# A change to a kernel

A Trainium2 kernel in raw Bass. Each change is traced through the code before it is run; then its result is given, and at the end why.

## The inputs

From the reference program:

~~~python
D_MODEL = 1024
BATCH = 1
SEQ = 1024
DEPTH = 2
DEC_BATCH = 8
DEC_SEQ = 4
PAST_LEN = 1024
PAGE_SIZE = 128
MIX_WIDTH = D_MODEL
HEAD_DIM = 64
RET_HEADS = 4
RET_V = MIX_WIDTH // 4 // RET_HEADS
RET_QK = RET_V // 2
RET_THETA = 10000.0
HG_HEADS = 4
HG_V = MIX_WIDTH // 4 // HG_HEADS
HG_K = HG_V
SWA_HD = HEAD_DIM
SWA_HEADS = (MIX_WIDTH // 2) // SWA_HD
SWA_KV = 2
SWA_GROUP = SWA_HEADS // SWA_KV
WINDOW = 128
SWA_BUF = WINDOW
ROT_DIM = SWA_HD // 4
ROPE_THETA = 500000.0
CHUNK = 128
D_FF = 4 * D_MODEL
ALPHA = (2.0 * DEPTH) ** 0.25
BETA = (8.0 * DEPTH) ** -0.25
LN_EPS = 1e-5
RMS_EPS = 1e-6
IN_SPLITS = (RET_HEADS * RET_QK, RET_HEADS * RET_QK, RET_HEADS * RET_V, RET_HEADS * RET_V,
             HG_HEADS * HG_K, HG_HEADS * HG_K, HG_HEADS * HG_V, HG_HEADS * HG_V,
             SWA_HEADS * SWA_HD, SWA_KV * SWA_HD, SWA_KV * SWA_HD)
V_PARTS = (2, 6, 10)
IN_COLS = sum(IN_SPLITS)
kernel_name = 'hymba_retention_hgrn2_swa_deepnorm_step'
def setup_inputs(seed: int = 0) -> dict:
    key = jax.random.key(seed)
    ks = jax.random.split(key, 20)
    nrm = jax.random.normal
    col_scale = jnp.concatenate([jnp.full((c,), BETA if i in V_PARTS else 1.0, jnp.float32)
                                 for i, c in enumerate(IN_SPLITS)])
    return {
        'x_prompt': nrm(ks[0], (BATCH, SEQ, D_MODEL), jnp.float32),
        'x_sample': nrm(ks[1], (DEC_BATCH, DEC_SEQ, D_MODEL), jnp.float32),
        'state_ret': 0.5 * nrm(ks[2], (DEPTH, DEC_BATCH, RET_HEADS, RET_QK, RET_V), jnp.float32),
        'state_hgrn': 0.5 * nrm(ks[3], (DEPTH, DEC_BATCH, HG_HEADS, HG_K, HG_V), jnp.float32),
        'cache_swa_k': nrm(ks[4], (DEPTH, DEC_BATCH, SWA_BUF, SWA_KV, SWA_HD), jnp.float32),
        'cache_swa_v': nrm(ks[5], (DEPTH, DEC_BATCH, SWA_BUF, SWA_KV, SWA_HD), jnp.float32),
        'w_in': nrm(ks[6], (DEPTH, D_MODEL, IN_COLS), jnp.float32) * (D_MODEL ** -0.5) * col_scale,
        'w_out': nrm(ks[7], (DEPTH, MIX_WIDTH, D_MODEL), jnp.float32) * (MIX_WIDTH ** -0.5) * BETA,
        'swa_sinks': 0.5 * nrm(ks[8], (DEPTH, SWA_HEADS), jnp.float32),
        'hg_lb_raw': 0.1 * nrm(ks[9], (DEPTH, HG_HEADS * HG_K), jnp.float32),
        'hg_norm_w': 1.0 + 0.1 * nrm(ks[10], (DEPTH, HG_V), jnp.float32),
        'ln_mix_g': 1.0 + 0.1 * nrm(ks[11], (DEPTH, D_MODEL), jnp.float32),
        'ln_mix_b': 0.1 * nrm(ks[12], (DEPTH, D_MODEL), jnp.float32),
        'w_up': nrm(ks[13], (DEPTH, D_MODEL, D_FF), jnp.float32) * (D_MODEL ** -0.5),
        'w_down': nrm(ks[14], (DEPTH, D_FF, D_MODEL), jnp.float32) * (D_FF ** -0.5) * BETA,
        'ln_ffn_g': 1.0 + 0.1 * nrm(ks[15], (DEPTH, D_MODEL), jnp.float32),
        'ln_ffn_b': 0.1 * nrm(ks[16], (DEPTH, D_MODEL), jnp.float32),
    }
def setup_inputs(seed=0):
    import zlib
    import numpy as np
    out = dict(_drawn_inputs(seed))
    spreads = {}
    factors = {'swa_sinks': 125.339, 'hg_norm_w': 3.218}
    for name, (base, spread) in spreads.items():
        noise = np.random.default_rng([zlib.crc32(name.encode()), seed]).standard_normal(out[name].shape)
        drawn = base * np.exp(spread * noise) if base else spread * noise
        out[name] = __import__('jax').numpy.asarray(drawn.astype(out[name].dtype))
    for name, factor in factors.items():
        out[name] = (out[name] * factor).astype(out[name].dtype)
    return out
~~~

## The kernel

This version passes the check below. Parts that the changes do not touch are left out, as marked.

~~~python
from contextlib import ExitStack
from typing import NamedTuple
import numpy as np
import concourse.bass as bass
from concourse import mybir
F32 = mybir.dt.float32
F32R = mybir.dt.float32r
I32 = mybir.dt.int32
F8 = mybir.dt.float8e4
ALU = mybir.AluOpType
ACT = mybir.ActivationFunctionType
AX = mybir.AxisListType.X
P = 128
DM = 1024
KT = DM // P
DEPTH = 2
SEQ = 1024
NB, NL = 8, 4
ROWS_S = NB * NL
TOK = SEQ + ROWS_S
CHUNKS = SEQ // P
# ... lines 22 to 53 left out
LEVEL_ORDER = [4, 5, 6, 0, 1, 2, 3]
# ... lines 55 to 88 left out
    same = (t[None, None, :] // NL == p[:, None, None] // NL) & (t[None, None, :] < ROWS_S)
# ... lines 90 to 120 left out
        self.sem, self.names, self.next = sem, names.split(), 0
    def step(self, name):
        assert self.names[self.next] == name, (self.names[self.next], name)
        self.next = (self.next + 1) % len(self.names)
        return self.sem
    def at(self, name, n):
        return n * len(self.names) + (self.names.index(name) + 2)
# ... lines 128 to 148 left out
LOW_THEN = {0: (3,), 1: (5,), 2: (7,), 3: (8,)}
LOW_AFTER = {}
HIGH_AT = {LATE * (G - 1): G for G in range(2, GROUPS_B)}
# ... lines 152 to 158 stand in the diff
    keys = list(PLACES)
    a = sum(PLACES[k] for k in keys[:keys.index((step, place))])
    b = a + PLACES[step, place]
# ... lines 162 to 164 left out
NPROD = len(PRODUCTS)
# ... lines 166 to 193 left out
def build(nc, A):
    ctx = ExitStack()
    with ctx:
# ... lines 197 to 276 left out
        s_keep, at = place("s_keep", [P, FBLOCKS, 512], F32, u0)
        t_keep, at = place("t_keep", [P, FBLOCKS, WIDTH], F32, at)
# ... lines 279 to 350 left out
        at = D0 + 16384
# ... lines 352 to 421 left out
        s0_r, at = place("s0_r", [P, NB, 64], F32, hb1_at)
        s0_h, at = place("s0_h", [P, 2, NB, 64], F32, at)
        spT, at = place("spT", [P, 2, P], F32, at)
        spN, at = place("spN", [P, 2, P], F32, at)
# ... lines 426 to 430 left out
        qm_r, _ = place("qm_r", [P, 4, NB, ROWS_S], F32, sb.here[0])
        cv = sb("cv", [P, NB, P])
        qm_h, _ = place("qm_h", [P, 2, 2, NB, ROWS_S], F32, sb.here[0])
# ... lines 434 to 436 left out
        parts, _ = place("parts", [P, 512], F32, r_qx_at)
        assert p1 <= mc0 and sb.here[0] <= mc0, (p1, sb.here[0], mc0)
        ps = ctx.enter_context(nc.psum_tensor("ps", [P, 8, 512], F32))
# ... lines 440 to 476 left out
        wo_hi_done = sem("wo_hi_done")
        wo_lo_done = sem("wo_lo_done")
# ... lines 479 to 524 left out
        hd = Steps(sem("heads_dve"), "kt diag a " + " ".join(f"c{i}" for i in LEVEL_ORDER))
# ... lines 526 to 531 left out
        wd = Steps(sem("window_dve"), "h0 h1 h4 h5 nmA skA h2 h3 h6 h7 band nmB skB denA rdenA denB rdenB o")
        wa = Steps(sem("window_act"), "e0 e1 e4 e5 skA e2 e3 e6 e7 skB n0 n1 n4 n5 n2 n3 n6 n7 TA TB0 TB hi")
        sdv = Steps(sem("state_dve"), "r0 r1 r2 r3 h0 h1 h2 h3")
        zp = Steps(sem("layer_pool"), "v")
        dp = Steps(sem("decode_pool"), "zh qh0 qh1 qh2 qh3 zr qr0 qr1 qr2 qr3 kd ks0 ks1")
        dpe = Steps(sem("decode_pe"), "ckT s T w o parts st_r")
        dd = Steps(sem("decode_dve"), "zx x0 x1 s mx m nm sk den rden p0 p1 T o0 o1 r hm h")
        da = Steps(sem("decode_act"), "ck e0 e1 sk T w o0 o1 parts")
# ... lines 540 to 654 left out
        def _(sp):
# ... lines 656 to 879 left out
            def mix(l):
                first, n7 = l * TILES, l * TILES + CHUNKS - 1
# ... lines 882 to 889 left out
                def dense(s, place):
                    late, out = units_at(s, place)
                    for v in late:
                        if v % LATE == LATE - 1 and v // LATE + 2 < GROUPS_B:
                            load_late(l, v // LATE + 2)
                        if v:
                            store_late(l, v - 1)
                    for unit in out:
                        load_wo(l, unit + 2)
# ... lines 899 to 902 left out
                def step(s):
                    if s == 7:
                        last_rows()
                    dense(s, "a1")
                    dense(s, "a2")
                    if s == 4:
                        dense(s, "c")
                        load_wo(l, 0)
                        load_wo(l, 1)
                        store_late(l, UNITS_B - 1)
                        rows_stored(UNITS_B - 1)
                        next_v(5)
                    if s != 3 and s + 2 < TILES:
                        next_h(s + 2)
                    if s == 5:
                        for name, src in (("s_swa_k", "cache_swa_k"), ("s_swa_v", "cache_swa_v")):
                            sp.dma_start(A[name][bass.ds(l, 1), :, 0:WIN - NL, :],
                                         A[src][bass.ds(l, 1), :, NL:WIN, :]).then_inc(cache_out, 16)
                    if s and s != 4 and s + 1 < TILES:
                        next_v(s + 1)
                    if s != 4:
                        for place in "bcde":
                            dense(s, place)
                    if s == 3:
                        rows_stored(LATE_FRONT)
                        next_h(5)
                def last_rows():
# ... lines 930 to 934 left out
                    sp.dma_start(s0_r[:], A["state_ret"][bass.ds(l, 1)].rearrange("l b h k v -> (h k) (l b) v"))\
                      .then_inc(s0_in, 16)
                    for pr in range(2):
                        sp.dma_start(s0_h[:, pr, :, :], A["state_hgrn"][bass.ds(l, 1), :, 2 * pr:2 * pr + 2, :, :]
                                     .rearrange("l b j k v -> (j k) (l b) v")).then_inc(s0_in, 16)
                dense(-1, "p")
                dense(-1, "q")
                for s in range(CHUNKS):
                    step(s)
                sp.wait_ge(wpe.sem, wpe.at("o", l * CHUNKS + (CHUNKS - 1)))
                sp.dma_start(ck[:], A["cache_swa_k"][bass.ds(l, 1)].rearrange("l b s c -> s (l b) c"))\
                  .then_inc(cache_in, 16)
                sp.dma_start(cv[:], A["cache_swa_v"][bass.ds(l, 1)].rearrange("l b s c -> s (l b) c"))\
# ... lines 948 to 953 stand in the diff
                    sp.dma_start(A["p_state_ret"][bass.ds(l, 1), h, :, :],
# ... lines 955 to 961 stand in the diff
                    rows = slice(NL * b, NL * b + NL)
                    sp.dma_start(A["s_swa_k"][bass.ds(l, 1), b, WIN - NL:WIN, :], rot_k[rows, :, :])\
# ... lines 964 to 966 left out
                sp.wait_ge(dd.sem, dd.at("h", l))
                sp.dma_start(A["s_state_ret"][bass.ds(l, 1)].rearrange("l b h k v -> (h k) (l b) v"), s0_r[:])\
                  .then_inc(decode_out, 16)
                for pr in range(2):
                    sp.dma_start(A["s_state_hgrn"][bass.ds(l, 1), :, 2 * pr:2 * pr + 2, :, :]
                                 .rearrange("l b j k v -> (j k) (l b) v"), s0_h[:, pr, :, :]).then_inc(decode_out, 16)
# ... lines 973 to 1096 left out
        def _(pe):
# ... lines 1098 to 1218 left out
            def mix(l):
# ... lines 1220 to 1231 left out
                def front_transposes(c, past):
# ... lines 1233 to 1237 left out
                    if past:
                        pe.wait_ge(sdv.sem, sdv.at("h3", past.w))
# ... lines 1240 to 1243 left out
                def heads_keys(c):
                    pe.wait_ge(gp.sem, gp.at("kst", c.n))
                    if not c.prompt:
                        pe.wait_ge(cd.sem, cd.before(c.n))
                    for j in range(2):
                        last = transpose(ps[:, 5 if c.prompt else 3, j * P:(j + 1) * P], g_ka[:, j, :], P)
                    last.then_inc(mpe.step("kt"), 1)
                def heads_weights(c, f):
                    if not c.prompt:
                        pe.wait_ge(da.sem, da.at("o1", l))
                        pe.wait_ge(dd.sem, dd.at("o1", l))
# ... lines 1255 to 1257 left out
                    for i in LEVEL_ORDER if c.prompt else (1, *DECODE_LEVELS):
                        bank, at = LEVEL_AT[i]
                        if i == 1:
# ... lines 1261 to 1264 left out
                            for pr in range(2):
                                last = nc.tensor.matmul(ps[:, 1, 384 + 2 * pr:386 + 2 * pr], g_p[:, pr, :], cst("sel"),
# ... lines 1267 to 1273 left out
                        if i == 6 and c.prompt:
                            pe.wait_ge(hd.sem, hd.at("kt", c.n))
                        if i == 3:
                            pe.wait_ge(cd.sem, cd.before(c.n))
                        for pr in range(2):
                            last = nc.tensor.matmul(ps[:, bank, at + pr * P:at + (pr + 1) * P], lev_x[:, i, pr, :],
                                                    lev_r[:, i, pr, :, :].rearrange("p a b -> p (a b)"),
                                                    start=True, stop=True)
                    last.then_inc(mpe.step("lev0"), 1)
                def front_scores(c, h, wave):
                    if wave == "A":
                        pe.wait_ge(ga.sem, ga.at("qT", c.n))
                        if h:
                            pe.wait_ge(hd.sem, hd.at("c0", h.n))
# ... lines 1288 to 1298 left out
                def front_ret(c, h):
                    if h:
                        pe.wait_ge(hd.sem, hd.at("c3", h.n))
# ... lines 1302 to 1305 left out
                def decode_keys(c, h):
                    pe.wait_ge(cache_in, (l + 1) * 32)
                    pe.wait_ge(hd.sem, hd.at("c3", h.n))
# ... lines 1309 to 1311 left out
                def decode_scores(c):
                    pe.wait_ge(dd.sem, dd.at("x1", l))
                    pe.wait_ge(da.sem, da.at("ck", l))
# ... lines 1315 to 1322 left out
                    last.then_inc(dpe.step("s"), 1)
                def heads_out(c, f):
                    x, rows = hv[c.p], c.rows
# ... lines 1326 to 1333 stand in the diff
                    else:
                        pe.wait_ge(dp.sem, dp.at("qr3", l))
# ... lines 1336 to 1342 left out
                    for pr in range(2):
                        c0 = 256 + pr * P
                        nc.tensor.matmul(ps[:, 0, c0:c0 + P], g_qe[:, pr, :], st_h[:, pr, :], start=True, stop=False)
                        for j in range(2):
                            at = c0 + 64 * j
                            last = nc.tensor.matmul(ps[0:rows, 0, at:at + 64], hg_a[0:rows, 2 * pr + j, 0:rows],
# ... lines 1349 to 1352 left out
                    pe.wait_ge(hd.sem, hd.at("kt", c.n))
                    if f and f.prompt:
                        pe.wait_ge(ga.sem, ga.at("qT", f.n))
                    elif f:
                        pe.wait_ge(dd.sem, dd.at("x1", l))
                    nc.tensor.matmul(ps[:, 2, 0:256], r_kd[c.p][:, :, :].rearrange("p a b -> p (a b)"),
                                     x[:, RV:RV + 256], start=True, stop=True)
                    for pr in range(2):
                        last = nc.tensor.matmul(ps[:, 2, 256 + pr * P:256 + (pr + 1) * P], g_kt[:, pr, :],
                                                x[:, HI + pr * P:HI + (pr + 1) * P], start=True, stop=True)
# ... lines 1363 to 1382 stand in the diff
                            last = nc.tensor.matmul(ps[d, 4, 64 * b:64 * b + 64], kdm[0:rows, b, d],
                                                    x[0:rows, RV + 64 * h:RV + 64 * h + 64], start=True, stop=True)
                    last.then_inc(dpe.step("st_r"), 1)
                    pe.wait_ge(da.sem, da.at("parts", l))
                    nc.tensor.matmul(ps[0:rows, 0, :], cst("sum4"), parts[:], start=True, stop=False)
# ... lines 1388 to 1396 left out
                def decode_states(c):
                    x, rows = hv[c.p], c.rows
                    pe.wait_ge(dp.sem, dp.at("ks1", l))
                    pe.wait_ge(dd.sem, dd.at("r", l))
                    for pr in range(2):
                        for b in range(NB):
                            for j in range(2):
                                d, at = slice(64 * j, 64 * j + 64), HI + pr * P + 64 * j
                                last = nc.tensor.matmul(ps[d, 4 + pr, 64 * b:64 * b + 64], ksm[0:rows, pr, b, d],
                                                        x[0:rows, at:at + 64], start=True, stop=True)
                    last.then_inc(mpe.step("st"), 1)
                def window_weights(c, h, wave):
# ... lines 1409 to 1411 left out
                    else:
                        pe.wait_ge(rd.sem, rd.at("a", c.n))
                        if h:
                            pe.wait_ge(hd.sem, hd.at("diag", h.n))
# ... lines 1416 to 1421 left out
                def window_out(c):
                    pe.wait_ge(wa.sem, wa.at("TB", c.w))
                    pe.wait_ge(rv.sem, rv.at("v", c.n))
                    for s in range(2):
                        for kv in range(2):
                            d = slice(64 * kv, 64 * kv + 64)
                            last = nc.tensor.matmul(ps[d, 4, :], s_v[:, s, d],
# ... lines 1429 to 1441 stand in the diff
                    for i in range(2):
                        to = slice(P * i, P * i + P)
                        for e in range(4):
                            r = slice(32 * e, 32 * e + 32)
                            nc.tensor.matmul(ps[r, 5, to], spT[:, i, r], cv[:, 4 * i + e, :], start=True, stop=False)
                        for e in range(4):
                            r = slice(32 * e, 32 * e + 32)
# ... lines 1449 to 1454 stand in the diff
                    last.then_inc(dpe.step("o"), 1)
                def heads_transposed(c, f):
                    rows = c.rows
                    pe.wait_ge(md.sem, md.at("rh", c.n))
                    if f and f.prompt:
                        pe.wait_ge(wa.sem, wa.at("TB", f.w))
                    elif f:
                        pe.wait_ge(rd.sem, rd.at("a", f.n))
                    for k in range(4):
                        last = transpose(ps[:, 3, k * P:k * P + rows], cat_h[0:rows, k * P:(k + 1) * P], rows)
                    last.then_inc(cpe.step("T"), 1)
                def dense(step, place):
                    late, out = units_at(step, place)
                    for v in late:
                        late_unit(l, v)
                    for unit in out:
                        out_unit(l, unit, unit, slice(0, 512))
                def mix_step(step):
                    g, f, h = chunk_at(l, step + 1), chunk_at(l, step), chunk_at(l, step - 1)
# ... lines 1474 to 1480 stand in the diff
                    if f and f.prompt:
                        front_scores(f, h, "A")
# ... lines 1483 to 1488 left out
                    dense(step, "b")
                    if f and f.prompt:
                        front_scores(f, h, "B")
                        dense(step, "c")
# ... lines 1493 to 1496 left out
                        dense(step, "d")
                        window_out(f)
# ... lines 1499 to 1511 stand in the diff
                dense(-1, "q")
                for step in range(TILES + 1):
# ... lines 1514 to 1531 left out
            def attend_out(l):
                pe.wait_ge(cd.sem, cd.at("lo", TILES * l + CHUNKS))
                for j in range(KT):
                    for half in range(2):
                        if j == 0 and half:
                            pe.wait_ge(dd.sem, dd.at("h", l))
# ... lines 1538 to 1569 left out
            def product(l, b, i, s):
# ... lines 1571 to 1575 left out
                past, m = 2 * i + s - 8, n
                if past < 0:
                    past, m = past + 2 * NPROD, n - 1
# ... lines 1579 to 1586 left out
                elif past < 2:
                    pe.wait_ge(xa.sem, xa.at(f"v{past}", m))
                else:
                    pe.wait_ge(xd.sem, xd.at(f"{LEAVES[past // 2]}{past % 2}", m))
# ... lines 1591 to 1725 left out
        def _(act):
# ... lines 1727 to 1729 left out
            copy = nc.scalar.copy
            def input_tile(t):
                rows, banks = tile_rows(t), 6 * (t % 2)
                act.wait_ge(spe.sem, spe.at("T", t))
                copy(u_hi[:, :, t * P:t * P + rows], both(ps[:, banks:banks + 2, :])[:, :, 0:rows]).then_inc(sa.step("hi"), 1)
# ... lines 1735 to 1752 left out
            def high(l, which, t):
                rows, banks = tile_rows(t), split_banks(l, which, t)
                act.wait_ge(spe.sem, spe.at("T", split_no(l, which, t)))
                copy(u_hi[:, :, t * P:t * P + rows], both(ps[:, banks:banks + 2, :])[:, :, 0:rows]).then_inc(sa.step("hi"), 1)
            def split_wi(l, G):
# ... lines 1758 to 1766 left out
                if l and not G:
                    copy(wi_first_hi[:], wi_first_raw[:]).then_inc(wi_hi_done, 1)
                elif n == 0:
                    copy(wi_hi[0][:, 0:4], wi_raw[:, 0:4]).then_inc(half_hi_done, 1)
                    copy(wi_hi[0][:, 4:8], wi_raw[:, 4:8]).then_inc(wi_hi_done, 1)
                else:
                    copy(wi_hi[q][:], wi_raw[:]).then_inc(wi_hi_done, 1)
            def store_unit(l, G, j):
# ... lines 1775 to 1778 left out
                copy(h_out[v % NHO][:], ps[:, 2 + v % 4, 0:GROUP]).then_inc(proj_free, 1)
            def split_late(l, G):
# ... lines 1781 to 1788 left out
                copy(wl_hi[G % 2][:], wl_raw[G % 2][:]).then_inc(wl_hi_done, 1)
            def flatten_late(l, v):
                n = UNITS_B * l + v
                act.wait_ge(late_ready, n + 1)
                copy(l_flat[:], ps[:, 6 + v % 2, 0:LATE_W]).then_inc(late_flat, 1)
            def rows_late(l, v):
# ... lines 1795 to 1798 left out
                copy(l_out[n % 2][:, 0:w], ps[:, 6 + v % 2, 0:w])
                copy(l_out[n % 2][0:ROWS_S, w:w + P], ps[0:ROWS_S, 6 + v % 2, w:w + P]).then_inc(late_free, 1)
# ... lines 1801 to 1836 left out
            def mix(l):
                def gates_sigmoid(c):
# ... lines 1839 to 1847 left out
                    copy(g_q[:], ps[:, 0, 256:512].rearrange("p (a b) -> p a b", a=2)).then_inc(gh.step("q"), 1)
# ... lines 1849 to 1858 left out
                def front_copies(c):
                    act.wait_ge(tpe.sem, tpe.at("r", c.n))
                    act.wait_ge(rd.sem, rd.at("qi", c.n))
                    copy(r_kT[:], ps[:, 1, P:2 * P]).then_inc(ga.step("kTr"), 1)
                    copy(s_kT[:, c.p, :], ps[:, 1, 2 * P:3 * P]).then_inc(ga.step("kTs"), 1)
                    act.wait_ge(tpe.sem, tpe.at("q", c.n))
                    copy(s_qT[:], ps[:, 2, :].rearrange("p (a b) -> p a b", a=4)).then_inc(ga.step("qT"), 1)
# ... lines 1866 to 1871 left out
                    nc.scalar.activation(these, these, ACT.Exp).then_inc(ga.step("E"), 1)
                    nc.scalar.activation(g_ka[:], g_ka[:], ACT.Exp).then_inc(ga.step("ka"), 1)
                def heads_square(c):
# ... lines 1875 to 1881 stand in the diff
                def heads_root(c):
                    rows = c.rows
                    act.wait_ge(md.sem, md.at("ms", c.n))
# ... lines 1885 to 1898 left out
                def window_weights(c):
                    act.wait_ge(wpe.sem, wpe.at("TA", c.w))
                    copy(probT[:, 0].rearrange("p k g s c -> p k (g s c)"), ps[:, 4:6, :]).then_inc(wa.step("TA"), 1)
                    act.wait_ge(wpe.sem, wpe.at("TB", c.w))
                    for kv, name in enumerate(("TB0", "TB")):
                        copy(probT[:, 1, kv].rearrange("p g s c -> p (g s c)"), ps[:, 1 + 2 * kv, :]).then_inc(wa.step(name), 1)
                def window_high(c):
                    act.wait_ge(wpe.sem, wpe.at("o", c.w))
                    copy(u_hi[:, 4:8, c.t * P:c.t * P + P], ps[:, 4, :].rearrange("p (k c) -> p k c", c=P))\
                        .then_inc(wa.step("hi"), 1)
                def decode_keys(c):
                    act.wait_ge(dpe.sem, dpe.at("ckT", l))
                    copy(ckT[:], both(ps[:, 4:6, :])).then_inc(da.step("ck"), 1)
                def decode_exps(c):
                    act.wait_ge(dd.sem, dd.at("sk", l))
                    for r in range(2):
# ... lines 1915 to 1926 stand in the diff
                    for kv in range(2):
                        d = slice(64 * kv, 64 * kv + 64)
                        src = ps[d, 4, 0:256].rearrange("p (b kv g l) -> p kv g b l", b=NB, kv=2, g=4)[:, kv]
                        copy(u_hi[d, 4:8, SEQ:TOK].rearrange("p g (b l) -> p g b l", b=NB), src)\
                            .then_inc(da.step(f"o{kv}"), 1)
                def heads_high(c):
                    act.wait_ge(cpe.sem, cpe.at("T", c.n))
                    copy(u_hi[:, 0:4, c.t * P:c.t * P + c.rows], ps[:, 3, :].rearrange("p (k c) -> p k c", c=P)[:, :, 0:c.rows])\
                        .then_inc(ca.step("hi"), 1)
                def dense(step, place):
                    late, out = units_at(step, place)
                    for v in late:
                        if v:
                            rows_late(l, v - 1)
                        flatten_late(l, v)
                        if v in HIGH_AT and (place != "c" or step == 0):
                            split_late(l, HIGH_AT[v])
                    for unit in out:
                        split_wo(l, unit + 1)
                        collect_out(l, unit, unit, slice(0, 512))
                def mix_step(step):
# ... lines 1948 to 1951 left out
                    dense(step, "a1")
                    dense(step, "a2")
# ... lines 1954 to 1957 left out
                        front_levels(f)
                    if h:
# ... lines 1960 to 1965 stand in the diff
                    if f and f.prompt:
                        window_exps(f, "B")
# ... lines 1968 to 1972 left out
                        if step < 5:
                            dense(step, "c")
# ... lines 1975 to 1987 stand in the diff
                    for v in units_at(step, "c")[0]:
                        if step and v in HIGH_AT:
                            split_late(l, HIGH_AT[v])
                    if f and f.prompt and step >= 5:
                        dense(step, "c")
                    if step == 4:
                        split_wo(l, 0)
                    if step == CHUNKS:
                        split_wo(l, KT + 1)
                split_late(l, 1)
                dense(-1, "p")
                gates_sigmoid(chunk_at(l, 0))
                gates_log(chunk_at(l, 0))
                dense(-1, "q")
                for step in range(TILES + 1):
                    mix_step(step)
            def split_wo(l, s):
                n, q = 16 * l + s, s % 2
                act.wait_ge(wo_in[q], 48 * (8 * l + s // 2 + 1))
                if s == 0:
                    act.wait_ge(late_ready, UNITS_B * (l + 1))
                elif s >= 2:
                    unit = s - 2 if s - 2 < KT else KT + 2 * (s - 2 - KT) + 1
                    act.wait_ge(out_ready, 24 * l + unit + 1)
                copy(wo_hi[q][:], wo_raw(s)[:]).then_inc(wo_hi_done, 1)
            def collect_out(l, j, unit, tok):
                bank = 6 + unit % 2 if unit < KT else 3 + (unit + 1) % 3
                act.wait_ge(out_ready, 24 * l + unit + 1)
                copy(acc(j, tok.start, tok.stop), ps[:, bank, 0:tok.stop - tok.start]).then_inc(out_free, 1)
            def split_wu(l, b):
                if b == 2:
                    act.wait_ge(wu_in[0], 16 * (2 * l + 2))
                    act.wait_ge(up_ready, up_no(l, 0, 1, 2) + 1)
                    for f in range(2):
                        cols = slice(f * P, f * P + P)
                        copy(wu_hi[:, :, cols], wu_raw[:, :, cols]).then_inc(wu_hi_done, 1)
# ... lines 2024 to 2026 left out
                copy(hi[:], raw[:]).then_inc(wu_hi_done, 1)
            def split_wd(l, n):
# ... lines 2029 to 2037 left out
                copy(wd_part("hi", j), src).then_inc(wd_hi_done, 1)
            def hid_high(l, n):
# ... lines 2040 to 2048 left out
                copy(hid_hi[j][:], src).then_inc(hid_hi_done, 1)
            def half_high(l, m):
                s = LAST_SIDES[l][m // DCHUNKS]
                act.wait_ge(half_in[m % 3], half_landed(l, m))
                copy(half("hi", m % 3, s), half("raw", m % 3, s)).then_inc(hid_hi_done, 1)
            def first_down(l, g):
                act.wait_ge(down_ready, step_done(l, DCHUNKS - 1, g))
                copy(quarter_of(0, 0, g), piece_of(g)).then_inc(down_free, 1)
            def attend_out(l):
# ... lines 2058 to 2060 left out
                for j in range(KT):
# ... lines 2062 to 2067 left out
                    if j + 2 < KT:
                        split_wo(l, KT + j + 2)
# ... lines 2070 to 2079 left out
            def side_high(l, s, m):
                act.wait_ge(tv[s].sem, tv[s].at(m.lower(), l))
                copy(t_hi[s][m][:], t_raw[s][m][:]).then_inc(ta[s].step(m), 1)
            def weight_high(l, b, i):
# ... lines 2084 to 2091 left out
                copy(wq_hi[m][:], w_quarter(m)).then_inc(wq_hi_done, 1)
            def first_product(l, b, s):
# ... lines 2094 to 2098 left out
                copy(v1[s][:], ps[:, bank_of(l, b, 0, s), 0:w]).then_inc(xa.step(f"v{s}"), 1)
# ... lines 2100 to 2200 left out
        def _(dve):
# ... lines 2202 to 2319 left out
            def mix(l):
# ... lines 2321 to 2360 left out
                def heads_keys(c):
                    dve.wait_ge(mpe.sem, mpe.at("kt", c.n))
                    v.tensor_copy(g_kt[:], ps[:, 5 if c.prompt else 3, 0:256].rearrange("p (a b) -> p a b", a=2))\
                        .then_inc(hd.step("kt"), 1)
                def heads_weights(c):
                    dve.wait_ge(mpe.sem, mpe.at("lev1", c.n))
                    v.tensor_copy(diag[:], ps[:, 1, 384:388]).then_inc(hd.step("diag"), 1)
                    dve.wait_ge(hd.sem, hd.at("diag", c.n))
                    v.tensor_tensor(hg_a[:], ident.unsqueeze(1).broadcast_to([P, 4, P]),
                                    diag[:, :].unsqueeze(2).broadcast_to([P, 4, P]), ALU.mult).then_inc(hd.step("a"), 1)
                    before = "a"
                    if not c.prompt:
                        dve.wait_ge(hd.sem, hd.at("a", c.n))
                        skip(dve, hd, "c4")
                        before = "c4"
                    for i in LEVEL_ORDER if c.prompt else DECODE_LEVELS:
                        half = HALVES[i]
                        dve.wait_ge(hd.sem, hd.at(before, c.n))
# ... lines 2379 to 2381 left out
                        v.copy_predicated(hg_a[:, :, :].rearrange("p h (k w) -> p h k w", w=2 * half)[:, :, :, half:],
# ... lines 2383 to 2385 left out
                            .then_inc(hd.step(f"c{i}"), 1)
                        before = f"c{i}"
                    if not c.prompt:
                        dve.wait_ge(hd.sem, hd.at("c6", c.n))
# ... lines 2390 to 2448 left out
                def decode_queries(c):
                    v.memset(qxs[:], 0.0).then_inc(dd.step("zx"), 1)
                    dve.wait_ge(ga.sem, ga.at("qT", c.n))
                    dve.wait_ge(dd.sem, dd.at("zx", l))
                    for kv in range(2):
                        d = slice(64 * kv, 64 * kv + 64)
                        v.tensor_copy(qxs[d, :, kv, :, :],
                                      ps[d, 2, :].rearrange("p (g t) -> p g t", g=4)[:, :, 0:ROWS_S]
                                      .rearrange("p g (b l) -> p b g l", b=NB)).then_inc(dd.step(f"x{kv}"), 1)
                def decode_masks(c):
                    dve.wait_ge(dpe.sem, dpe.at("s", l))
                    v.tensor_tensor(s_prob[:], ps[:, 4:6, 0:WIN + ROWS_S],
                                    cst("smask").rearrange("p (a b) -> p a b", a=2), ALU.add).then_inc(dd.step("s"), 1)
                    dve.wait_ge(dd.sem, dd.at("s", l))
                    v.tensor_reduce(mx[:, 0:2], s_prob[:], axis=AX, op=ALU.max).then_inc(dd.step("mx"), 1)
                    dve.wait_ge(dd.sem, dd.at("mx", l))
                    sink = sink_r[:, 0:1].broadcast_to([P, 2])
                    v.scalar_tensor_tensor(out=m[:, 0:2], in0=mx[:, 0:2], scalar=0.125, in1=sink, op0=ALU.mult,
                                           op1=ALU.max).then_inc(dd.step("m"), 1)
                    dve.wait_ge(dd.sem, dd.at("m", l))
                    v.tensor_scalar(nm[:, 0:2], m[:, 0:2], -1.0, None, ALU.mult).then_inc(dd.step("nm"), 1)
                    v.tensor_tensor(sk[:, 0:2], sink, m[:, 0:2], ALU.subtract).then_inc(dd.step("sk"), 1)
# ... lines 2471 to 2496 left out
                def heads_states_r(c):
                    dve.wait_ge(mpe.sem, mpe.at("st", c.n))
                    for h in range(4):
                        d, e = slice(32 * h, 32 * h + 32), slice(64 * h, 64 * h + 64)
                        v.scalar_tensor_tensor(out=st_r[d, e], in0=st_r[d, e], scalar=float(np.exp(P * LG[h])),
                                               in1=ps[d, 2, e], op0=ALU.mult, op1=ALU.add).then_inc(sdv.step(f"r{h}"), 1)
                def heads_states_h(c):
                    for h in range(4):
                        pr, j = h // 2, h % 2
                        d = slice(64 * j, 64 * j + 64)
                        a = 256 + pr * P + 64 * j
                        v.scalar_tensor_tensor(out=st_h[d, pr, d], in0=st_h[d, pr, d],
                                               scalar=g_eb[c.p][d, pr, P - 1:P],
                                               in1=ps[d, 2, a:a + 64], op0=ALU.mult, op1=ALU.add)\
                            .then_inc(sdv.step(f"h{h}"), 1)
                def decode_states_r(c):
                    dve.wait_ge(dpe.sem, dpe.at("st_r", l))
                    v.scalar_tensor_tensor(out=s0_r[:], in0=s0_r[:], scalar=cst("past4"),
                                           in1=ps[:, 4, :].rearrange("p (b c) -> p b c", b=NB),
                                           op0=ALU.mult, op1=ALU.add).then_inc(dd.step("r"), 1)
                    last_b = g_eb[c.p][:, :, 0:ROWS_S].rearrange("p a (b l) -> p a b l", b=NB)[:, :, :, NL - 1:NL]
                    v.tensor_tensor(s0_h[:], s0_h[:], last_b.broadcast_to([P, 2, NB, 64]), ALU.mult)\
                        .then_inc(dd.step("hm"), 1)
                def decode_states_h(c):
                    dve.wait_ge(dd.sem, dd.at("hm", l))
                    dve.wait_ge(mpe.sem, mpe.at("st", c.n))
                    v.tensor_tensor(s0_h[:], s0_h[:], ps[:, 4:6, :].rearrange("p a (b c) -> p a b c", b=NB), ALU.add)\
                        .then_inc(dd.step("h"), 1)
                def decode_probs(c):
                    dve.wait_ge(da.sem, da.at("sk", l))
                    v.tensor_tensor(den[:, 0:2], ssum[:, 0:2], esk[:, 0:2], ALU.add).then_inc(dd.step("den"), 1)
                    dve.wait_ge(dd.sem, dd.at("den", l))
                    v.reciprocal(rden[:, 0:2], den[:, 0:2]).then_inc(dd.step("rden"), 1)
                    dve.wait_ge(dd.sem, dd.at("rden", l))
# ... lines 2531 to 2539 stand in the diff
                        src = ps[d, 4, 0:256].rearrange("p (b kv g l) -> p kv g b l", b=NB, kv=2, g=4)[:, kv]
                        tok = (d, slice(4, 8), slice(SEQ, TOK))
                        v.tensor_tensor(u_lo[tok].rearrange("p g (b l) -> p g b l", b=NB), src,
                                        u_hi[tok].rearrange("p g (b l) -> p g b l", b=NB), ALU.subtract)\
                            .then_inc(dd.step(f"o{kv}"), 1)
# ... lines 2545 to 2549 left out
                def heads_low(c):
                    dve.wait_ge(ca.sem, ca.at("hi", c.n))
                    tok = slice(c.t * P, c.t * P + c.rows)
                    v.tensor_tensor(u_lo[:, 0:4, tok], ps[:, 3, :].rearrange("p (k c) -> p k c", c=P)[:, :, 0:c.rows],
                                    u_hi[:, 0:4, tok], ALU.subtract).then_inc(cd.step("lo"), 1)
                def mix_step(step):
                    g, f, h = chunk_at(l, step + 1), chunk_at(l, step), chunk_at(l, step - 1)
# ... lines 2557 to 2564 stand in the diff
                        heads_low(past)
                    if step == 0:
                        split_late(2)
# ... lines 2568 to 2580 left out
                        decode_states_r(h)
                    if h:
                        heads_moments(h)
# ... lines 2584 to 2612 stand in the diff
                split_late(1)
                gates_sigmoid(chunk_at(l, 0))
                gates_clip(chunk_at(l, 0), None)
# ... lines 2616 to 2925 left out
        def _(pool):
# ... lines 2927 to 2929 left out
            def mix(l):
# ... lines 2931 to 3022 left out
                def heads(c):
                    n, p, rows = c.n, c.p, c.rows
                    if not c.prompt:
                        bm = cst("bm").rearrange("p (b t) -> p b t", b=NB)
                        pool.wait_ge(dpe.sem, dpe.at("s", l))
                        g_.memset(qm_h[:], 0.0).then_inc(dp.step("zh"), 1)
                        pool.wait_ge(dp.sem, dp.at("zh", l))
                        pool.wait_ge(gp.sem, gp.at("qe", n))
                        for k in range(4):
                            j, pr = k // 2, k % 2
# ... lines 3033 to 3038 stand in the diff
                        g_.memset(qm_r[:], 0.0).then_inc(dp.step("zr"), 1)
                        pool.wait_ge(dp.sem, dp.at("zr", l))
                        pool.wait_ge(rd.sem, rd.at("qi", n))
                        for k in range(4):
                            d = slice(32 * k, 32 * k + 32)
                            g_.tensor_tensor(qm_r[d, k], r_qi[p][d, 0:rows].unsqueeze(1).broadcast_to([32, NB, rows]), bm[d],
                                             ALU.mult).then_inc(dp.step(f"qr{k}"), 1)
                        pool.wait_ge(rv.sem, rv.at("kd", n))
                        pool.wait_ge(dp.sem, dp.at("qr3", l))
                        g_.tensor_tensor(kdm[0:rows], r_kd[p][0:rows].rearrange("p a b -> p (a b)").unsqueeze(1)
                                         .broadcast_to([rows, NB, P]), tb, ALU.mult).then_inc(dp.step("kd"), 1)
                        pool.wait_ge(hd.sem, hd.at("kt", n))
                        pool.wait_ge(mpe.sem, mpe.at("lev0", n))
                        for j in range(2):
                            g_.tensor_tensor(ksm[0:rows, j], g_kt[0:rows, j, :].unsqueeze(1).broadcast_to([rows, NB, P]),
                                             tb, ALU.mult).then_inc(dp.step(f"ks{j}"), 1)
                        split_wo(l, KT + 1)
                def mix_step(step):
# ... lines 3057 to 3059 left out
                    if step - 1 in OUT_AFTER:
                        if f:
                            pool.wait_ge(gc.sem, gc.at("c1", f.n))
                        for out in OUT_AFTER[step - 1]:
                            split_wo(l, out)
                    if f:
                        for G in LOW_BEFORE.get(step, ()):
                            split_late(l, G)
                        if step in OUT_BEFORE:
                            split_wo(l, OUT_BEFORE[step])
# ... lines 3070 to 3089 left out
            def split_wo(l, s):
                pool.wait_ge(wo_hi_done, 16 * l + s + 1)
                g_.tensor_tensor(wo_lo[s % 2][:], wo_raw(s)[:], wo_hi[s % 2][:], ALU.subtract).then_inc(wo_lo_done, 1)
# ... lines 3093 to 3112 left out
            for l in range(DEPTH):
# ... lines 3114 to 3117 left out
                for j in range(KT - 2):
                    split_wo(l, KT + j + 2)
# ... lines 3120 to 3139 left out
    data = {k: a[k] for k in INPUTS}
# ... lines 3141 to 3165 left out
~~~

## The check

Each version is built for the chip and then run in the instruction-level simulator with its race detector on. The run must end, and the outputs must be finite and agree with the reference within bounds. A version can fail by a data race, a semaphore race, a deadlock, NaN or inf, wrong values, a read of memory that it has not written, or a refusal by the build. The simulator fills memory that was never written with NaN and refuses most reads of bytes that still belong to an earlier tile. The race detector takes semaphore waits and drains, with what follows from them, as order. Queue order serves between TensorE's matmuls and transposes, except in the row-tile case below; on another engine it does not order a compute instruction's write after an earlier compute instruction's read, whatever the distance. It also counts as data races, when nothing orders them, two engines on one PSUM bank and 32-partition quadrant, reads included; two matmuls from different row tiles of one tiling mode into one bank and quadrant; and two Pool instructions in which different Q7 cores both read or both write the same 16 partitions, the cores being counted from each operand's start partition. A wait on an engine's compute instruction covers its earlier compute instructions. Most reads of SBUF or PSUM bytes last written under another tensor's name are refused, padding included.

## Change 1, to the kernel above

~~~diff
--- before.py
+++ after.py
@@ -152,7 +152,7 @@
 LOW_DVE = (1, 2)
 SILU_LATE = (4, 5, 6)
 OUT_BEFORE = {5: 1, 6: 3, 7: 5, 8: 7}
-OUT_AFTER = {4: (0,), 5: (2,), 6: (4,), 7: (6,), 8: (8,)}
+OUT_AFTER = {4: (0,), 5: (2,), 6: (4,), 7: (6,)}
 def units_at(step, place):
     if (step, place) not in PLACES:
         return range(0), range(0)
@@ -948,6 +948,7 @@
                   .then_inc(cache_in, 16)
                 load_x(l, 0, 0)
                 dense(CHUNKS, "a1")
+                dense(CHUNKS, "d")
                 sp.wait_ge(sdv.sem, sdv.at("h3", l * CHUNKS + (CHUNKS - 1)))
                 for h in range(4):
                     pr, j = h // 2, h % 2
@@ -955,7 +956,6 @@
                                  st_r[32 * h:32 * h + 32, 64 * h:64 * h + 64]).then_inc(state_out, 16)
                     sp.dma_start(A["p_state_hgrn"][bass.ds(l, 1), h, :, :],
                                  st_h[64 * j:64 * j + 64, pr, 64 * j:64 * j + 64]).then_inc(state_out, 16)
-                dense(CHUNKS, "d")
                 sp.wait_ge(rp.sem, rp.at("kc", l * TILES + CHUNKS))
                 sp.wait_ge(rv.sem, rv.at("v", l * TILES + CHUNKS))
                 for b in range(NB):
@@ -1326,8 +1326,8 @@
                     pe.wait_ge(v_in[c.p], c.loads * 32)
                     pe.wait_ge(gp.sem, gp.at("qe", c.n))
                     pe.wait_ge(rd.sem, rd.at("a", c.n))
-                    pe.wait_ge(hd.sem, hd.at("c3", c.n))
                     if c.prompt:
+                        pe.wait_ge(hd.sem, hd.at("c3", c.n))
                         pe.wait_ge(sdv.sem, sdv.before(c.w))
                         pe.wait_ge(zd.sem, zd.at("h", l))
                         nc.tensor.matmul(ps[:, 0, 0:256], r_qi[c.p][:], st_r[:], start=True, stop=False)
@@ -1363,20 +1363,23 @@
                     last.then_inc(mpe.step("st"), 1)
                 def decode_heads_out(c):
                     x, rows = hv[c.p], c.rows
+                    pe.wait_ge(sdv.sem, sdv.at("h3", l * CHUNKS + CHUNKS - 1))
+                    pe.wait_ge(dd.sem, dd.at("x1", l))
                     for h in range(4):
                         for b in range(NB):
                             r = slice(32 * (b % 4), 32 * (b % 4) + 32)
-                            nc.tensor.matmul(ps[r, 1, 64 * h:64 * h + 64], qm_r[:, h, b, :], s0_r[:, b, :],
+                            nc.tensor.matmul(ps[r, 2, 64 * h:64 * h + 64], qm_r[:, h, b, :], s0_r[:, b, :],
                                              start=(b < 4), stop=(b >= 4))
                     for pr in range(2):
                         for j in range(2):
                             at = 256 + pr * P + 64 * j
                             for b in range(NB):
                                 r = slice(32 * (b % 4), 32 * (b % 4) + 32)
-                                last = nc.tensor.matmul(ps[r, 1, at:at + 64], qm_h[:, j, pr, b, :], s0_h[:, pr, b, :],
+                                last = nc.tensor.matmul(ps[r, 2, at:at + 64], qm_h[:, j, pr, b, :], s0_h[:, pr, b, :],
                                                         start=(b < 4), stop=(b >= 4))
                     last.then_inc(dpe.step("parts"), 1)
                     pe.wait_ge(dp.sem, dp.at("kd", l))
+                    pe.wait_ge(hd.sem, hd.at("c3", c.n))
                     for b in range(NB):
                         for h in range(4):
                             d = slice(32 * h, 32 * h + 32)
@@ -1429,13 +1432,14 @@
                                                     probT[:, :, kv, :, s, :],
                                                     start=(s == 0), stop=(s == 1))
                     last.then_inc(wpe.step("o"), 1)
-                def decode_window(c):
+                def decode_window(c, h):
                     pe.wait_ge(dd.sem, dd.at("p1", l))
                     for r in range(2):
                         transpose(ps[:, 4, r * P:(r + 1) * P], s_prob[:, r, 0:WIN], P)
                     for r in range(2):
                         last = transpose(ps[0:ROWS_S, 4, (2 + r) * P:(3 + r) * P], s_prob[:, r, WIN:WIN + ROWS_S], P)
                     last.then_inc(dpe.step("T"), 1)
+                    heads_transposed(h, c)
                     pe.wait_ge(da.sem, da.at("T", l))
                     pe.wait_ge(dd.sem, dd.at("T", l))
                     pe.wait_ge(rv.sem, rv.at("v", c.n))
@@ -1449,6 +1453,7 @@
                             last = nc.tensor.matmul(ps[r, 5, to], spN[0:ROWS_S, i, r], s_v[0:ROWS_S, 0, :],
                                                     start=False, stop=True)
                     last.then_inc(dpe.step("w"), 1)
+                    heads_keys(c)
                     pe.wait_ge(da.sem, da.at("w", l))
                     for i in range(2):
                         last = transpose(ps[:, 4, i * P:(i + 1) * P], s_prob[:, i, 0:P], P)
@@ -1474,7 +1479,8 @@
                     if f:
                         front_transposes(f, chunk_at(l, step - 2))
                     if h:
-                        heads_keys(h)
+                        if h.prompt:
+                            heads_keys(h)
                         heads_weights(h, f)
                     dense(step, "a1")
                     dense(step, "a2")
@@ -1499,13 +1505,13 @@
                     elif f:
                         decode_scores(f)
                         dense(step, "d")
-                        decode_window(f)
+                        decode_window(f, h)
                     dense(step, "e")
                     if step == 4:
                         late_turn(l, UNITS_B - 1)
-                    if h:
-                        if not h.prompt:
-                            decode_states(h)
+                    if h and not h.prompt:
+                        decode_states(h)
+                    if h and not (f and not f.prompt):
                         heads_transposed(h, f)
                 dense(-1, "p")
                 gate_transposes(chunk_at(l, 0), None, None)
@@ -1875,7 +1881,7 @@
                     rows = c.rows
                     if not c.prompt:
                         act.wait_ge(dpe.sem, dpe.at("parts", l))
-                        copy(parts[:], ps[:, 1, :]).then_inc(da.step("parts"), 1)
+                        copy(parts[:], ps[:, 2, :]).then_inc(da.step("parts"), 1)
                     act.wait_ge(mpe.sem, mpe.at("o", c.n))
                     nc.scalar.activation(rms_sq[0:rows], ps[0:rows, 0, :].rearrange("p (a b) -> p a b", a=8), ACT.Square)\
                         .then_inc(ma.step("sq"), 1)
@@ -1915,12 +1921,13 @@
                         nc.scalar.activation(s_prob[:, r, :], s_prob[:, r, :], ACT.Exp, bias=nm[:, r:r + 1], scale=0.125,
                                              accum_out=ssum[:, r:r + 1]).then_inc(da.step(f"e{r}"), 1)
                     nc.scalar.activation(esk[:, 0:2], sk[:, 0:2], ACT.Exp).then_inc(da.step("sk"), 1)
-                def decode_window(c):
+                def decode_window(c, h):
                     rows = c.rows
                     act.wait_ge(dpe.sem, dpe.at("T", l))
                     act.wait_ge(dd.sem, dd.at("T", l))
                     copy(spN[0:rows, :, :], ps[0:rows, 4, 256:512].rearrange("p (a b) -> p a b", a=2))\
                         .then_inc(da.step("T"), 1)
+                    heads_high(h)
                     act.wait_ge(dpe.sem, dpe.at("w", l))
                     copy(s_prob[:, :, 0:P], ps[:, 5, 0:256].rearrange("p (a b) -> p a b", a=2)).then_inc(da.step("w"), 1)
                     act.wait_ge(dpe.sem, dpe.at("o", l))
@@ -1960,6 +1967,8 @@
                         heads_square(h)
                     if f and f.prompt:
                         window_exps(f, "A")
+                    elif f:
+                        decode_exps(f)
                     if h:
                         heads_root(h)
                     dense(step, "b")
@@ -1975,13 +1984,12 @@
                         dense(step, "d")
                         window_high(f)
                     elif f:
-                        decode_exps(f)
                         dense(step, "d")
-                        decode_window(f)
+                        decode_window(f, h)
                     dense(step, "e")
                     if step == 4:
                         rows_late(l, UNITS_B - 1)
-                    if h:
+                    if h and not (f and not f.prompt):
                         heads_high(h)
                     if f and f.prompt and g:
                         gates_log(g)
@@ -2531,9 +2539,12 @@
                     for r in range(2):
                         v.tensor_scalar(s_prob[:, r, :], s_prob[:, r, :], rden[:, r:r + 1], None, ALU.mult)\
                             .then_inc(dd.step(f"p{r}"), 1)
-                def decode_window(c):
+                def decode_window(c, h):
                     dve.wait_ge(dpe.sem, dpe.at("T", l))
                     v.tensor_copy(spT[:], ps[:, 4, 0:256].rearrange("p (a b) -> p a b", a=2)).then_inc(dd.step("T"), 1)
+                    heads_states_r(h)
+                    heads_states_h(h)
+                    heads_low(h)
                     for kv in range(2):
                         d = slice(64 * kv, 64 * kv + 64)
                         dve.wait_ge(da.sem, da.at(f"o{kv}", l))
@@ -2557,8 +2568,6 @@
                     past = chunk_at(l, step - 2)
                     if f:
                         front_queries(f)
-                    if past and not h.prompt:
-                        heads_low(past)
                     if h:
                         heads_keys(h)
                     if past and h.prompt:
@@ -2584,29 +2593,29 @@
                     if f and f.prompt:
                         front_masks(f, "B")
                         window_sums(f, "A")
+                    if f and not f.prompt:
+                        decode_probs(f)
                     if h:
                         heads_rstd(h)
                     if step in SILU_LATE:
                         front_silu(f)
                     if f and f.prompt:
                         window_sums(f, "B")
-                    elif f:
-                        decode_probs(f)
                     if h:
                         heads_merge(h)
-                    if h and h.prompt:
+                    if f and f.prompt and h:
                         heads_states_r(h)
                     if f and f.prompt and g:
                         gates_sigmoid(g)
                         gates_clip(g, h)
-                    if h and h.prompt:
+                    if f and f.prompt and h:
                         heads_states_h(h)
                     if f and f.prompt:
                         if g:
                             gates_keys(g)
                         window_low(f)
                     elif f:
-                        decode_window(f)
+                        decode_window(f, h)
                     if h and not h.prompt:
                         heads_low(h)
                         decode_states_h(h)
@@ -3033,6 +3042,7 @@
                             d = slice(64 * j, 64 * j + 64)
                             g_.tensor_tensor(qm_h[d, j, pr], g_qe[d, pr, 0:rows].unsqueeze(1).broadcast_to([64, NB, rows]),
                                              bm[d], ALU.mult).then_inc(dp.step(f"qh{k}"), 1)
+                        split_wo(l, KT)
                         tb = cst("tb")[0:rows].unsqueeze(2).broadcast_to([rows, NB, P])
                         pool.wait_ge(dpe.sem, dpe.at("o", l))
                         pool.wait_ge(dp.sem, dp.at("qh3", l))
~~~

### Trace

1. Hunks in order.
- Pool: `split_wo(l, 8)` leaves `OUT_AFTER` and enters `heads(decode)` as `split_wo(l, KT)`; `wo_lo[0]`, `wo_lo_done`.
- SP: `dense(CHUNKS, "d")` moves above the wait on `sdv` "h3".
- PE `heads_out`: the `hd` "c3" wait becomes prompt-only; for decode it moves before "st_r".
- PE `decode_heads_out`: bank 1 becomes bank 2; new waits `sdv` "h3", `dd` "x1". ACT `parts` copy reads bank 2.
- PE `decode_window`: gains `heads_transposed(h, c)` after "T" and `heads_keys(c)` after "w"; both leave `mix_step`.
- ACT: `heads_high(h)` moves into `decode_window`; `decode_exps` moves before `heads_root`.
- DVE: `heads_states_r/h(h)` and `heads_low(h)` move into `decode_window`; `decode_probs` moves before `heads_rstd`; step-9 `heads_low(past)` goes.

2. Numbers. CHUNKS = 8, TILES = 9. Steps 0 to 7 are untouched: `f.prompt` holds there, so `f and f.prompt and h` equals `h and h.prompt`. Step 8 has f = decode (n = 8), h = chunk 7. Step 9 has h = decode, f none.

3. Do the `Steps` orders survive? `mpe`: chunk 7 "kt, lev, o, st" all fall early in step 8; decode "kt" follows in `decode_window`, then decode "lev0" in step 9. Cycle intact. `da`: "ck e0 e1 sk T w": `decode_exps` must follow `decode_keys`; that call lies in left-out lines 1960 area. DVE `decode_masks` precedes `heads_rstd`-side work (otherwise `decode_probs` could not be placed there), position left out. `dd`: "sk den rden p0 p1 T o0 o1 r": kept. `sdv`, `cpe`, `ca`, `cd`: one pass per chunk, as before. Counts agree.

4. Step 8, deadlock among PE, ACT, DVE? DVE `decode_probs` waits `da` "sk"; ACT `decode_exps` waits `dd` "sk", which DVE gives earlier in `decode_masks`, after `dpe` "s". PE `decode_scores` waits `dd` "x1", `da` "ck". ACT `heads_root(7)` waits `md` "ms", from `heads_moments` before `decode_probs`. DVE `heads_rstd` then waits on ACT's root, which follows the exps. No cycle, provided PE's `dense(8,"b")` before `decode_scores` does not wait on ACT's `dense(8,"b")`, now after `decode_exps`; SP issues only "a1" and "d" at step 8, which points to no units at "b".

5. PE `decode_window`: "T", then `heads_transposed(7)` waits `md` "rh" (DVE `heads_merge`, before DVE `decode_window`) and `rd` "a" of decode. ACT: `da` "T", then `heads_high(7)` waits `cpe` "T": given. DVE: `dd` "T", states (`mpe` "st" of chunk 7, given), `heads_low(7)` waits `ca` "hi": given. PE `heads_keys(decode)` after "w" waits `gp` "kst" at n = 8 and `cd.before(8)`, the "lo" of chunk 7, which DVE gives without needing "w" or "o". Pool "kst" for decode comes from the gates; Pool waits on `dpe` "o" only inside `heads(decode)`, later. Its exact place is left out. No cycle in the printed lines.

6. Bank 3 in step 8. Transposes write it; ACT reads; DVE reads after `ca` "hi"; PE `heads_keys` writes `ps[:, 3, 0:256]` after `cd.before`, covering DVE's read and through it ACT's. DVE `heads_keys(decode)` in step 9 reads after `mpe` "kt". The next PE write of bank 3, `heads_transposed(decode)`, waits `md` "rh", later on DVE. `g_ka` for decode is read after "kst", the same wait as before. Closed by `cd.before(c.n)`.

7. Removed step-9 `heads_low(past)`: its wait on `ca` "hi" moved with it. `g_kt` write by DVE in step 9 follows `mpe` "kt", which on PE follows chunk 7's state matmuls. Held.

8. Bank 2 for `parts`. Earlier readers: DVE states of chunk 7 (closed by `sdv` "h3" at 7, covering r0..r3 too), DVE `decode_queries` (`dd` "x1"), ACT `s_qT` copy (DVE waited `ga` "qT" before x0). ACT's `parts` read follows `dpe` "parts"; DVE's bank-2 reads ended before that. Flags: per quadrant, b<4 starts and b≥4 adds before the next column group starts, same pattern, new bank. Bank 2's next writer is outside the printed lines.

9. Dropped "c3" wait before the `parts` matmuls. They read `qm_r`, `qm_h`, `s0_r`, `s0_h` and write bank 2. `qr3` wait remains and covers `qh*`. Do DVE's decode levels read bank 2? `LEVEL_AT` is left out; `if i == 3: pe.wait_ge(cd...)` and the `kt` wait at i == 6 tie levels to banks 3 and 5. "st_r" into bank 4 and the `hg_a` matmuls come after the relocated "c3". The bank-0 write `cst("sum4")` also follows it. Bank 0's earlier reader, chunk 7 merge, precedes "c3" on DVE. Closed.

10. `st_r`, `st_h` on DVE moved later; PE in step 9 waits `sdv`; `g_eb[c.p]` of chunk 7 is read there, the other parity belongs to decode, and no g exists at step 8 to overwrite it. SP stores still wait "h3".

11. SP order. Previously `dense(8,"d")` followed "h3". Now DVE's "h3" comes after PE "T", after PE `dense(8,"d")`. SP's `load_wo(l, unit + 2)` precedes the wait, so no cycle; its own waits in `load_wo` are left out. Did the load lean on the "h3" wait for order? It writes `wo_raw`, unrelated to states unless aliased; placements left out.

12. Pool `split_wo(l, 8)`. Old place: `mix_step(9)` start, `step - 1 = 8`. New: inside `heads(decode)`, after the `qh` ops, before `split_wo(l, KT + 1)`. `wo_lo_done` order 7, 8, 9 is kept. It waits `wo_hi_done` ≥ 16l+9; ACT gives it in `dense(8,"d")` for unit 7, after `out_ready` ≥ unit 6+1, covering PE's read of `wo_lo[0]`. Its users are in `attend_out`. It sits before `dpe` "o" wait; PE "o" needs "kst", issued earlier by Pool if gates precede `heads(decode)`; the old `split_wo(8)` already came after step 8. The `qh` ops now run without the implied ACT `dense(8,"d")` order; `qm_h` aliases a tensor placed in left-out lines, guarded by `dpe` "s".

13. ACT `decode_exps` earlier: it writes `s_prob`, `ssum`, `esk` after `dd` "sk", later on DVE than chunk 7's window reads. DVE writes `den`, `rden` after `da` "sk". `heads_high(7)` writes `u_hi[:,0:4]` after `cpe` "T", its old wait.

14. PE `heads_weights(decode)` lost the preceding `heads_keys` waits, but those ran earlier on the same queue; `da`/`dd` "o1" remain.

15. Weighing. No printed line yields a fault. The residual risks are aliasing of `qm_h` or `wo_raw` and an unseen cycle at step 8. The riskiest new accesses are the bank-2 `parts` matmuls, closed by `pe.wait_ge(sdv.sem, sdv.at("h3", ...))`, and the early bank-3 key transposes, closed by `cd.before(c.n)`. The forecast is a pass.

Verdict before the run: it passes the check (chance of passing: 62 in 100).

### Result

The version failed with a data race.

~~~text
RaceCondition: Serialization hazard (Pool instruction with Q7 core 0 reading SBUF partitions 64-79 then Pool instruction with Q7 core 4 reading SBUF partitions 64-79): the earlier instruction is Pool instruction #372 and engine Pool is only synchronized with Pool instructions through #368 when the current instruction issues; two Q7 cores both reading, or both writing, the same 16 SBUF partitions at the same time can corrupt data and hang the Pool engine (seen on trn2 hardware). Make the Pool engine wait for the earlier instruction's completion before it issues the current one.
Earlier instruction:
I-30047 :  PL TensorTensor out=[dt.float32@qm_h_287_set+66304:[[1024, 64], [1, 256]]] in=[dt.float32@g_qe_241_set+16512:[[256, 64], [0, 8], [1, 32]], dt.float32@const_70_set+115659:[[1784, 64], [1, 256]]] op=AluOpType.mult  update:S[decode_pool]++1
Current instruction:
I-30049 :  PL TensorTensor wait:S[wo_hi_done]>=9 out=[dt.float32r@wo_lo0_214_set:[[1024, 128], [1, 1024]]] in=[dt.float32@wo_in_lo0_216_set:[[1024, 128], [1, 1024]], dt.float32r@wo_hi0_212_set:[[1024, 128], [1, 1024]]] op=AluOpType.subtract  update:S[wo_lo_done]++1
~~~

## Trying a fix

The message names two Pool instructions that both read partitions 64-79: core 0 in #372, the product into `qm_h` from `g_qe`, and core 4 in the subtraction of `split_wo(l, KT)`, which waits `wo_hi_done` >= 9. The products with `j = 1` start at partition 64, so their core 0 serves 64-79; the subtraction starts at 0, so there core 4 does. Pool is synchronized only through #368, likely the `zh` memset: four products from there end at #372, `qh3`. The added `split_wo(l, KT)` stands before the only wait on `qh3`, and the wait on `wo_hi_done` covers no `qh` product. A wait on `qh3` must precede the subtraction; it covers `qh2` too. Placing it there keeps the split ahead of the `dpe` "o" wait. Afterwards, `zr` covers the split before the `qr` products, and the last split follows operands starting at 0.

~~~diff
--- before.py
+++ after.py
@@ -3043,4 +3043,5 @@
                             g_.tensor_tensor(qm_h[d, j, pr], g_qe[d, pr, 0:rows].unsqueeze(1).broadcast_to([64, NB, rows]),
                                              bm[d], ALU.mult).then_inc(dp.step(f"qh{k}"), 1)
+                        pool.wait_ge(dp.sem, dp.at("qh3", l))
                         split_wo(l, KT)
                         tb = cst("tb")[0:rows].unsqueeze(2).broadcast_to([rows, NB, P])
~~~

The wait on `qh3` orders all four products before the subtraction, so no two cores share partitions 64-79. The Pool products depend on nothing after them in its queue, so the wait adds no cycle, and no semaphore count changes. Later `qr` products stay covered by `zr`, whose memset follows the split. The remaining risk is a second fault hidden by the first, in the bank 2 `parts`, the moved state updates or the earlier exponentials. Chance of passing: 80 in 100.

The patched version passed the check.

The run confirms that the wait on "qh3" removes the race and that no second fault was hidden behind it; the patched version was not run on a chip. The patch cures the fault. It gives up only the overlap of the last `qm_h` products with `split_wo(l, KT)` and keeps the whole change. The older wait on "qh3" below it is now redundant. No other printed place needs mending.

## Why change 1 failed

The rule that decides the case is the check's: cores are counted from each operand's start partition, and two cores that both read the same 16 partitions race even when they share no tensor. The Trainium skill, GPSIMD Engine Reference, agrees that consecutive Pool instructions are no barrier between Q7 cores.

Before the change, the wait on "qh3" stood between the `qh` loop and the next Pool instruction.

On trn2, such a meeting has been seen to corrupt data and hang the engine; whether the two meet depends on timing.

The trace in hindsight. Step 12 placed the call correctly, "inside `heads(decode)`, after the `qh` ops", then checked `wo_lo_done` order, `wo_hi_done`, `wo_lo[0]`, the `dpe` "o" wait and the aliasing of `qm_h`. It never compared the start partitions of the Pool neighbours. The printed `d = slice(64 * j, 64 * j + 64)` against the full `[:]` operands of `split_wo`, the check's rule on Q7 cores, and the hunk's context, where the wait on "qh3" stands below the new call, showed the race.

Step 12's "unit 6+1" is right: for s = 8, `s - 2` is 6, so ACT waits `out_ready` >= 24l+7. Step 15's "No printed line yields a fault" is false, and its forecast of a pass with it; its list of risks leaves out the start partitions at the Pool insertion. Of the two accesses that it called riskiest, the bank-2 `parts` matmuls and the early bank-3 key transposes, neither was reported in the run of the patched version.

To carry over. When a Pool instruction is moved, compare it with each Pool instruction before or after it, adjacent or not, unless a wait or drain that covers the earlier of the two stands between them: reads with reads and writes with writes. If the start partitions differ while the partition ranges overlap, look for a wait or an explicit drain between them that covers the earlier one, the wait for example on its own semaphore or on that of a later Pool compute instruction before the second one, even when the tensors differ. Check whether the insertion lands above a wait that used to close the block.
